# A change to a kernel

A Trainium2 kernel in raw Bass. Each change is traced through the code before it is run; then its result is given, and at the end why.

## The inputs

From the reference program:

~~~python
D_MODEL = 1024
BATCH = 1
SEQ = 1024
DEPTH = 1
D_MIX = D_MODEL
D_CONV = D_MIX // 2
CONV_GROUPS = 8
D_GLA = D_MIX - D_CONV
GLA_HEADS = 4
HEAD_V = D_GLA // GLA_HEADS
HEAD_K = HEAD_V // 2
D_GLA_K = GLA_HEADS * HEAD_K
GATE_RANK = 16
GATE_NORMALIZER = 16.0
CHUNK = 64
D_FF = 2816
CONV_WIDTH = 3
EPS = 1e-6
SPLIT_SIZES = (D_CONV, D_CONV, D_CONV,
               D_GLA_K, D_GLA_K, D_GLA, D_GLA,
               GATE_RANK, GATE_RANK)
D_IN = sum(SPLIT_SIZES)
N_MIXERS = 2
RMS_EPS = 1e-6
MLA_HEADS = 8
QK_NOPE_DIM = 128
QK_ROPE_DIM = 64
V_HEAD_DIM = 128
Q_LORA_RANK = 384
KV_LORA_RANK = 256
ROPE_THETA = 10000.0
Q_BLOCK = 128
MLA_WIDTH = MLA_HEADS * V_HEAD_DIM
MLA_QK_DIM = QK_NOPE_DIM + QK_ROPE_DIM
MLA_IN_WIDTH = Q_LORA_RANK + KV_LORA_RANK + QK_ROPE_DIM + MLA_WIDTH
HYENA_WIDTH = D_MODEL
HYENA_ORDER = 2
SHORT_CONV = 3
POS_EMB_DIM = 33
POS_BANDS = (POS_EMB_DIM - 1) // 2
FILTER_HIDDEN = 64
N_DIRS = 2
DECAY_TARGET = 1e-2
FAST_DECAY_PCT = 0.3
def setup_inputs(seed=0):
    out = dict(first_inputs(seed))
    for name, value in second_inputs(seed + 1).items():
        if name != "x":
            out[name + "_2"] = value
    return out
def setup_inputs(seed=0):
    import zlib
    import numpy as np
    out = dict(_drawn_inputs(seed))
    spreads = {}
    factors = {'gate_bias_fwd': 4.613,
     'gate_bias_bwd': 4.299,
     'l0_norm_2': 8.0,
     'l0_q_norm_2': 8.0,
     'l0_kv_norm_2': 8.0,
     'final_norm_2': 5.9}
    for name, (base, spread) in spreads.items():
        noise = np.random.default_rng([zlib.crc32(name.encode()), seed]).standard_normal(out[name].shape)
        drawn = base * np.exp(spread * noise) if base else spread * noise
        out[name] = jnp.asarray(drawn.astype(out[name].dtype))
    for name, factor in factors.items():
        out[name] = (out[name] * factor).astype(out[name].dtype)
    return out
~~~

## The kernel

This version passes the check below. Parts that the changes do not touch are left out, as marked.

~~~python
from contextlib import ExitStack
import concourse.bass as bass
from concourse import mybir
ACT = mybir.ActivationFunctionType
ALU = mybir.AluOpType
AX = mybir.AxisListType
F32 = mybir.dt.float32
F32R = mybir.dt.float32r
U8 = mybir.dt.uint8
P = 128
T = 1024
HT = 512
D = 1024
KT = D // P
TT = T // P
FF = 2816
FT = FF // P
HEADS = 4
CH = 64
NCH = T // CH
DMA = 16
# ... lines 22 to 26 left out
CT = QT + KVT
SOFT = (P + ROPE) ** -0.5
RING = 3
STG = 2
U_CONV = 13
U_OUT = 25
U_FF = 33
U_LOOP = U_FF + 4
# ... lines 35 to 37 left out
NU = 133
C_PRE, C_POST, C_FPRE, C_FPOST, C_L0, C_FIN = (KT * n for n in range(6))
C_CN = 6 * KT
C_HN = C_CN + CT
# ... lines 42 to 45 left out
NC = C_LOW + 1
def block_kernel(nc, xT, w_units, cols, w_gate, cos_t, sin_t, ident_t, mask_t, outT):
    ctx = ExitStack()
    with ctx:
        def sem(name):
            return ctx.enter_context(nc.semaphore(name))
# ... lines 52 to 56 left out
        mix = nc.dram_tensor("mix", (12 * P, T), F32, kind="Internal").ap()
# ... lines 58 to 61 left out
        col = sb("col", [P, NC])
        idn = sb("idn", [P, P])
# ... lines 64 to 69 left out
        rstd = sb("rstd", [P, T])
        root = sb("root", [P, T])
        sq = sb("sq", [P, 2, T])
        stat = sb("stat", [P, 4, 4])
        xin, = over(("xin", [P, KT, T], F32))
        spill, sgo, gc, gb, conv, prod = over(
            ("spill", [P, 3, T], F32), ("sgo", [P, T], F32), ("gc", [P, T], F32), ("gb", [P, T], F32),
            ("conv", [P, T], F32), ("prod", [P, T + 2], F32))
        qd, kd, vt, _s, scf, scb, ty, qk1 = over(
# ... lines 79 to 86 left out
        ybh, ybl, qk0, ko, kot, vv, spv1 = over(
            ("ybh", [P, 4, T], F32R), ("ybl", [P, 4, T], F32R), ("qk0", [P, 2, T], F32), ("ko", [P, T], F32),
            ("kot", [P, T], F32), ("vv", [P, 2, T], F32), ("spv1", [P, NCH, P], F32))
        pth, ptl, vh, vl, pp = over(
            ("pth", [P, TT, HT], F32R), ("ptl", [P, TT, HT], F32R), ("vh", [P, TT, 2 * P], F32R),
            ("vl", [P, TT, 2 * P], F32R), ("pp", [P, 4, T], F32))
        y3, res = over(("y3", [P, KT, T], F32), ("res", [P, KT, T], F32))
        sb("region2", [P, 16 * T])
        yah, yal, cum, m01, lr, wg = over(
            ("yah", [P, 4, T], F32R), ("yal", [P, 4, T], F32R), ("cum", [P, HEADS, T], F32),
            ("m01", [P, T], F32), ("lr", [32, T], F32), ("wg", [32, HEADS, P], F32))
        _y, _z, spv0, sc0, dec = over(
            ("pad3", [P, 8, T], F32), ("pad4", [P, HEADS, T], F32), ("spv0", [P, NCH, P], F32),
            ("sc0", [P, T], F32), ("dec", [P, 2, NCH], F32))
        _w, xr = over(("pad5", [P, 12, T], F32), ("xr", [P, 2, T], F32))
        ah, al, cc, uu = over(("ah", [P, 4, T], F32R), ("al", [P, 4, T], F32R), ("cc", [P, 2, T], F32),
                              ("uu", [P, 2, T + 2], F32))
        kph, kpl, cost, sint, cl, cq, acc = over(
            ("kph", [P, T], F32R), ("kpl", [P, T], F32R), ("cost", [P, T], F32), ("sint", [P, T], F32),
            ("cl", [P, CT, T], F32R), ("cq", [P, CT, T], F32), ("acc", [P, T], F32))
        _a, _b, knh, knl, rope, qhi = over(
            ("pad6", [P, 4, T], F32), ("pad7", [P, CT, T], F32), ("knh", [P, 2, T], F32R),
# ... lines 109 to 114 stand in the diff
            return psum[:, 2 * n:2 * n + 2, :].rearrange("p a b -> p (a b)")
        def head_parts(k):
            if k < CT:
                return ch[:, k, :], cl[:, k, :]
            if k < CT + 2:
                return knh[:, k - CT, :], knl[:, k - CT, :]
            return kph[:, :], kpl[:, :]
        def chunk_kv(c):
            q = c // 2
            return bank(4 + 2 * (c % 2) + q // 4)[:, q % 4 * P:q % 4 * P + P]
        w_loaded = [sem(f"w_loaded{i}") for i in range(STG)]
        w_high, w_split = sem("w_high"), sem("w_split")
        unit_done = sem("unit_done")
        col_in, const_in, x_in = sem("col_in"), sem("const_in"), [sem(f"x_in{k}") for k in range(KT)]
        ones_set, m01_set, pad_set = sem("ones_set"), sem("m01_set"), sem("pad_set")
        mask_set = sem("mask_set")
        h_hi, h_lo, sq_ready, sq_used = sem("h_hi"), sem("h_lo"), sem("sq_ready"), sem("sq_used")
        root_ready, rstd_ready, evac = sem("root_ready"), sem("rstd_ready"), sem("evac")
        go_silu, spilled = sem("go_silu"), [sem(f"spilled{j}") for j in range(3)]
        gate_done, gate_fn, la_ready, cum_ready = sem("gate_done"), sem("gate_fn"), sem("la_ready"), sem("cum_ready")
# ... lines 135 to 141 stand in the diff
        sc_ready, o_done, osq_ready, osum_done = sem("sc_ready"), sem("o_done"), sem("osq_ready"), sem("osum_done")
        oroot, o_norm, yb_hi, yb_lo = sem("oroot"), sem("o_norm"), sem("yb_hi"), sem("yb_lo")
        acc_step, half_sum, half_root, half_rstd = sem("acc_step"), sem("half_sum"), sem("half_root"), sem("half_rstd")
        half_tile = sem("half_tile")
        xr_in, res_scaled, res_ready, res_out = [sem("xr_in0"), sem("xr_in1")], sem("res_scaled"), sem("res_ready"), sem("res_out")
        yo_zero, up_evac, tap_sum = sem("yo_zero"), sem("up_evac"), sem("tap_sum")
        act_silu, a_mul, a_hi, a_lo = sem("act_silu"), sem("a_mul"), sem("a_hi"), sem("a_lo")
        down_done, down_evac = sem("down_done"), sem("down_evac")
        rope_in, rope_part, kp_sum, kp_hi, kp_lo = sem("rope_in"), sem("rope_part"), sem("kp_sum"), sem("kp_hi"), sem("kp_lo")
        csq_ready, cacc_step, csum_done, c_root, c_rstd = sem("csq_ready"), sem("cacc_step"), sem("csum_done"), sem("c_root"), sem("c_rstd")
        c_norm, c_hi, c_lo = sem("c_norm"), sem("c_hi"), sem("c_lo")
        gate_silu, gate_out = sem("gate_silu"), [sem(f"gate_out{j}") for j in range(3)]
        piece_done, piece_hi, piece_out = sem("piece_done"), sem("piece_hi"), sem("piece_out")
        qp_part, qp_sum, qp_hi, qp_lo = sem("qp_part"), sem("qp_sum"), sem("qp_hi"), sem("qp_lo")
        s_done, s_max, s_bias, s_exp = sem("s_done"), sem("s_max"), sem("s_bias"), sem("s_exp")
        s_inv, p_ready, t_done, pt_hi, pt_lo = sem("s_inv"), sem("p_ready"), sem("t_done"), sem("pt_hi"), sem("pt_lo")
        pv_done, og_ready = sem("pv_done"), sem("og_ready")
        gate_in, head_out = [sem(f"gate_in{g}") for g in range(2)], [sem(f"head_out{g}") for g in range(2)]
        o_in, oh_ready, ol_ready = [sem("o_in0"), sem("o_in1")], sem("oh_ready"), sem("ol_ready")
        res_in, half_done, y_scaled = [sem(f"res_in{m}") for m in range(KT)], sem("half_done"), sem("y_scaled")
        fin_half, out_half = sem("fin_half"), sem("out_half")
        fsq_ready, facc_step, fin_ready, out_done = sem("fsq_ready"), sem("facc_step"), sem("fin_ready"), sem("out_done")
        block = ctx.enter_context(nc.Block())
        def wait(eng, s, v):
            if not isinstance(v, int) or v > 0:
                eng.wait_ge(s, v)
        PIECES = (
# ... lines 169 to 171 left out
        AHEAD = ("K0", "K1", "N0", "R0")
        PAIR = len(PIECES[0]) + len(PIECES[1])
        def pieces(pair, par, step, place, last):
            base, found = pair * PAIR + (len(AHEAD) + len(PIECES[0]) * par), []
            for j, (at, where, kind, bk) in enumerate(PIECES[par]):
                if (at, where) == (step, place) and not (last and par and kind in AHEAD):
                    before = max((k + 1 for k in range(j) if PIECES[par][k][3] == bk), default=bk - 7)
                    found.append((base + j, kind, bk, base + before))
            return found
        def out_of_6(pair, par, step):
            last = max(j for j, p in enumerate(PIECES[par]) if p[0] <= step and p[3] == 6)
            return pair * PAIR + (len(AHEAD) + len(PIECES[0]) * par) + last + 1
        @block.sync
        def _(sync):
            def load(u, s, reuse):
                if reuse is not None:
                    sync.wait_ge(w_split, reuse)
# ... lines 189 to 198 stand in the diff
                sync.wait_ge(fin_half, k + 1)
                sync.dma_start(outT[k, :, 0:HT], y3[:, k, 0:HT]).then_inc(out_half, DMA)
            sync.wait_ge(out_half, KT * DMA)
        @block.gpsimd
        def _(pool):
            pool.memset(ones[:, :], 1.0)
            pool.memset(epsc[:, :], EPS).then_inc(ones_set, 1)
            pool.memset(m01[:, :], 1.0).then_inc(m01_set, 1)
            pool.wait_ge(m01_set, 1)
            chunks = m01[:, :].rearrange("p (n c) -> p n c", c=CH)
            pool.memset(chunks[0:CH, :, 0:1], 0.0).then_inc(m01_set, 1)
            pool.wait_ge(m01_set, 2)
            pool.memset(chunks[CH:P, :, CH - 1:CH], 0.0).then_inc(m01_set, 1)
            pool.wait_ge(m01_set, 3)
            def split(u, s, slot_, loaded, used):
                pool.wait_ge(w_loaded[s], loaded)
                if used is not None:
                    pool.wait_ge(unit_done, used)
                pool.tensor_tensor(wh[:, slot_], wstage[:, s], ones[:, :].unsqueeze(1).to_broadcast([P, 8, P]),
                                   ALU.mult).then_inc(w_high, 1)
# ... lines 219 to 233 stand in the diff
                pool.tensor_tensor(y3[:, k, 0:HT], y3[:, k, 0:HT], rstd[:, 0:HT], ALU.mult).then_inc(fin_half, 1)
        @block.tensor
        def _(pe):
            SPLIT = ((wh, 0), (wh, 1), (wl, 0))
            def products(out, wslot, b, x, xk, start, stop):
                for n, (w, part) in enumerate(SPLIT):
                    for half in range(2):
                        t = slice(half * HT, half * HT + HT)
                        mm = pe.matmul(out[:, t], w[:, wslot, b, :], x[part][:, xk, t],
                                       start=start and n == 0, stop=stop and n == 2)
                return mm
            def unit(out, wslot, x):
                for k in range(KT):
                    mm = products(out, wslot, k, x, k, k == 0, k == KT - 1)
                mm.then_inc(unit_done, 1)
            def first_units(wslots, n):
                for k in range(KT):
                    pe.wait_ge(h_lo, n * KT + k + 1)
                    for j, wslot in enumerate(wslots):
                        mm = products(slot(j), wslot, k, (hh, hl), k, k == 0, k == KT - 1)
                        if k == KT - 1:
                            mm.then_inc(unit_done, 1)
                    pe.wait_ge(sq_ready, n * KT + k + 1)
                    sums(slot(3), sq[:, k % 2, :], k == 0, k == KT - 1).then_inc(sq_used, 1)
# ... lines 258 to 267 left out
            pe.wait_ge(w_split, 1)
            first_units((0,), 0)
            def spilled_units(i):
                for j in range(3):
                    pe.wait_ge(w_split, i * 3 + (j + 2))
                    if isinstance(i, int):
                        if j == 2:
                            pe.wait_ge(evac, 1)
                    else:
                        pe.wait_ge(evac, i * 3 + (j - 1))
                    unit(slot((1 + j) % 3), (1 + j) % 3, H)
            spilled_units(0)
            with pe.Fori(1, 4) as i:
                spilled_units(i)
            pe.wait_ge(const_in, 3 * DMA)
            for g in range(HEADS):
                pe.wait_ge(evac, 11 + g)
                for half in range(2):
                    t = slice(half * HT, half * HT + HT)
                    mm = pe.matmul(slot((13 + g) % 3)[:, t], wg[:, g, :], lr[:, t], start=True, stop=True)
                mm.then_inc(gate_done, 1)
            with pe.Fori(0, 4) as j:
                for r in range(3):
# ... lines 291 to 330 stand in the diff
                pe.wait_ge(state_step, 30 * (h + 1))
                if h:
                    pe.wait_ge(oroot, h)
                for n in range(TT):
                    tok = slice(n * P, (n + 1) * P)
                    pe.matmul(slot(0)[:, tok], vv[:, h % 2, tok], sc[:, tok], start=n % 4 == 0, stop=False,
                              skip_group_check=True)
                    for c in (2 * n, 2 * n + 1):
                        tok = slice(c * CH, (c + 1) * CH)
# ... lines 340 to 369 stand in the diff
                t = slice(half * HT, half * HT + HT)
                for k, (x, xk) in enumerate(Y):
                    if half and k == KT // 2:
                        pe.wait_ge(acc_step, KT)
                        sum_half(0, 6)
                    for n, (w, part) in enumerate(SPLIT):
                        mm = pe.matmul(bank(4 + half), w[:, (U_FF - 1) % RING, k, :], x[part][:, xk, t],
                                       start=k == 0 and n == 0, stop=k == KT - 1 and n == 2)
                mm.then_inc(unit_done if half else half_done, 1)
            pe.wait_ge(acc_step, KT + 1)
            sum_half(1, 7)
            pe.wait_ge(w_split, U_FF + 2)
            pe.wait_ge(evac, 37)
            pe.wait_ge(half_root, 2)
            first_units((U_FF % RING, (U_FF + 1) % RING), 1)
            for j in range(2, 4):
                pe.wait_ge(w_split, U_FF + j + 1)
                if j == 3:
                    pe.wait_ge(root_ready, 2)
                unit(slot(j), (U_FF + j) % RING, H)
            def down(base, buf, groups, wslot=(U_LOOP + 4) % RING):
                pe.wait_ge(w_split, base + 2)
                pe.wait_ge(a_lo, groups * 2 + 2)
                for m in range(KT):
                    if not isinstance(groups, int) or groups or m >= 2:
# ... lines 395 to 400 left out
                    else:
                        mm.then_inc(unit_done, 2)
            def ff_group(i, d, first):
                base = i * 12 + (U_LOOP + 6 * d)
                for j in range(4):
                    pe.wait_ge(w_split, base + (j + 1))
# ... lines 407 to 414 left out
            pe.wait_ge(w_split, U_L0)
# ... lines 416 to 470 left out
            def piece(number, kind, bk, out_before, pair, par):
# ... lines 472 to 484 left out
                else:
                    for n in range(2):
                        tok = slice((2 * half + n) * P, (2 * half + n + 1) * P)
# ... lines 488 to 525 left out
            def head_pair(pair, first, last):
                for par in range(2):
                    for n in range(8):
                        scores(pair, par, n)
                        before = (pair, 0) if par else (pair - 1, 1)
# ... lines 531 to 596 left out
        def _(act):
            act.dma_start(col[:, :], cols).then_inc(col_in, DMA)
# ... lines 599 to 601 left out
            act.dma_start(idn[:, :], ident_t).then_inc(const_in, DMA)
            act.dma_start(rstd[:, 0:2 * P], mask_t).then_inc(const_in, DMA)
            def high_and_square(src, gain, n, k):
                act.activation(hh[:, k, :], src, ACT.Copy, scale=col[:, gain + k:gain + k + 1]).then_inc(h_hi, 1)
                if n * KT + k >= 2:
                    act.wait_ge(sq_used, n * KT + k - 1)
                act.activation(sq[:, k % 2, :], src, ACT.Square).then_inc(sq_ready, 1)
            def take_root(out, src, count, done, signal):
                act.activation(out, src, ACT.Sqrt, bias=epsc[:, :], scale=1.0 / count).then_inc(signal, 1)
            def half_roots(half, n, count):
                act.wait_ge(half_sum, count)
                take_root(root[:, half * HT:half * HT + HT], bank(n), D, None, half_root)
# ... lines 614 to 619 left out
            take_root(root[:, :], slot(3), D, None, root_ready)
            def spills(i):
                for j in range(3):
                    act.wait_ge(evac, i * 3 + (j + 2))
# ... lines 624 to 626 left out
                    act.dma_start(mix[bass.ds(i * (3 * P) + j * P, P), :], spill[:, j, :]).then_inc(spilled[j], DMA)
            with act.Fori(0, 4) as i:
                spills(i)
            act.wait_ge(rstd_ready, 1)
            for g in range(HEADS):
                z = sq[:, g % 2, :]
                act.wait_ge(evac, 14 + g)
                if g:
                    act.wait_ge(la_ready, g)
                act.activation(root[:, :], z, ACT.Abs).then_inc(gate_fn, 1)
                act.wait_ge(gate_fn, 3 * g + 1)
# ... lines 638 to 712 stand in the diff
                act.wait_ge(unit_done, m + (U_OUT + 1))
                act.activation(yo[:, m, :], slot((b + 1) % 3), ACT.Copy)
                if not isinstance(m, int) or m >= 2:
                    act.wait_ge(acc_step, m - 1)
                act.activation(sq[:, b % 2, :], slot((b + 1) % 3), ACT.Square).then_inc(evac, 1)
            act.wait_ge(yb_lo, HEADS)
            for m in range(KT - 1):
                out_tile(m, m)
            for half in range(2):
                t = slice(half * HT, half * HT + HT)
                act.wait_ge(*((unit_done, U_FF) if half else (half_done, 1)))
                act.activation(yo[:, KT - 1, t], bank(4 + half), ACT.Copy)
                if half == 0:
                    act.wait_ge(acc_step, KT - 2)
                act.activation(sq[:, 1, t], bank(4 + half), ACT.Square).then_inc(evac if half else half_tile, 1)
# ... lines 728 to 738 left out
            def ff_pair(p, b):
# ... lines 740 to 742 left out
                act.activation(ah[:, b, :], cc[:, 1, :], ACT.Copy).then_inc(a_hi, 1)
            ff_pair(0, 0)
            ff_pair(1, 1)
            def ff_group(i, d, first):
                for j in range(2):
                    if not first:
                        act.wait_ge(unit_done, i * 12 + (U_LOOP + 6 * d - 6 + 0))
# ... lines 750 to 814 left out
            def normalise(pair, par, n):
                c = pair * 16 + (8 * par + n)
                act.wait_ge(s_inv, c + 1)
                act.activation(pp[:, n % 4, :], pp[:, n % 4, :], ACT.Copy,
                               scale=stat[:, n % 4, 3:4]).then_inc(p_ready, 1)
# ... lines 820 to 848 left out
            def head_pair(pair, first, last):
                for par in range(2):
                    before = (pair, 0) if par else (pair - 1, 1)
# ... lines 852 to 904 left out
            for m in range(KT - 1):
# ... lines 906 to 909 left out
                act.activation(y3[:, m, :], y3[:, m, :], ACT.Copy,
                               scale=col[:, C_FIN + m:C_FIN + m + 1]).then_inc(y_scaled, 1)
            for half in range(2):
# ... lines 913 to 916 left out
                act.activation(y3[:, KT - 1, t], y3[:, KT - 1, t], ACT.Copy,
                               scale=col[:, C_FIN + KT - 1:C_FIN + KT]).then_inc(y_scaled, 1)
# ... lines 919 to 924 left out
        def _(dve):
# ... lines 926 to 952 left out
            def spills(i):
                for j in range(3):
                    dve.wait_ge(unit_done, i * 3 + (j + 2))
# ... lines 956 to 962 left out
            for g in range(HEADS):
                z = sq[:, g % 2, :]
                dve.wait_ge(gate_done, g + 1)
                dve.tensor_scalar(z, slot((13 + g) % 3), col[:, C_BIAS + g:C_BIAS + g + 1], None,
                                  ALU.add).then_inc(evac, 1)
                dve.wait_ge(gate_fn, 3 * g + 3)
                dve.scalar_tensor_tensor(z, z, 0.0, root[:, :], ALU.min, ALU.subtract).then_inc(la_ready, 1)
                dve.wait_ge(la_ready, g + 1)
                dve.tensor_tensor_scan(cum[0:CH, g, :], m01[0:CH, :], z[0:CH, :], 0.0, ALU.mult,
                                       ALU.add).then_inc(cum_ready, 1)
                dve.tensor_tensor_scan(cum[CH:P, g, ::-1], m01[CH:P, ::-1], z[CH:P, ::-1], 0.0, ALU.mult,
                                       ALU.add).then_inc(cum_ready, 1)
            dve.wait_ge(pad_set, 1)
            with dve.Fori(0, 4) as j:
                tap = lambda n: col[:, bass.ds(j * 3 + (C_CA + n), 1)]
                dve.wait_ge(unit_done, j * 3 + (U_CONV + 1))
                scaled(gc[:, :], slot(2), evac)
                dve.wait_ge(unit_done, j * 3 + (U_CONV + 2))
                scaled(prod[:, 1:T + 1], slot(0), evac)
                dve.wait_ge(evac, j * 3 + 19)
                dve.tensor_tensor(prod[:, 1:T + 1], prod[:, 1:T + 1], gc[:, :], ALU.mult).then_inc(prod_ready, 1)
                dve.wait_ge(prod_ready, j + 1)
                dve.wait_ge(conv_mid, j + 1)
                dve.scalar_tensor_tensor(conv[:, :], prod[:, 0:T], tap(0), conv[:, :], ALU.mult,
                                         ALU.add).then_inc(conv_sum, 1)
                dve.wait_ge(conv_sum, j * 3 + 1)
                dve.scalar_tensor_tensor(conv[:, :], prod[:, 2:T + 2], tap(2), conv[:, :], ALU.mult,
                                         ALU.add).then_inc(conv_sum, 1)
                dve.wait_ge(unit_done, j * 3 + (U_CONV + 3))
                scaled(gb[:, :], slot(1), evac)
                dve.wait_ge(evac, j * 3 + 20)
                dve.wait_ge(conv_sum, j * 3 + 2)
                dve.tensor_tensor(conv[:, :], conv[:, :], gb[:, :], ALU.mult).then_inc(conv_sum, 1)
                dve.wait_ge(ya_hi, j + 1)
                dve.tensor_tensor(yal[:, j, :], conv[:, :], f32(yah[:, j, :]), ALU.subtract).then_inc(ya_lo, 1)
            dve.memset(scf[:, :], 0.0)
            dve.memset(scb[:, :], 0.0)
            dve.wait_ge(unit_done, U_OUT)
            for spv in (spv0, spv1):
                dve.memset(spv[0:CH, 0, :], 0.0)
# ... lines 1003 to 1026 stand in the diff
                if h or s:
                    dve.wait_ge(sc_ready, 2 * h + s)
                dve.copy_predicated(scf[:, :], mask[:, 0, :], bank(2))
                dve.copy_predicated(scb[:, :], mask[:, 1, :], bank(3)).then_inc(sc_masked, 1)
                dve.wait_ge(sc_masked, 2 * h + s + 1)
                dve.tensor_tensor(sc[:, s * HT:(s + 1) * HT], scf[:, :], scb[:, :], ALU.add).then_inc(sc_ready, 1)
            def states(h):
                spv = (spv0, spv1)[h % 2]
                dve.wait_ge(kv_done, h + 1)
                if h >= 2:
                    dve.wait_ge(o_done, h - 1)
                for n in range(NCH - 1):
                    for way, rows, c, to in ((0, slice(0, CH), n, n + 1),
                                             (1, slice(CH, P), NCH - 1 - n, NCH - 2 - n)):
                        if n:
                            dve.wait_ge(state_step, 30 * h + 2 * (n - 1) + way + 1)
                        dve.scalar_tensor_tensor(spv[rows, to, :], spv[rows, c, :],
# ... lines 1044 to 1074 stand in the diff
                    dve.tensor_copy(out, src).then_inc(signal, 1)
                else:
                    dve.wait_ge(signal, count)
                    dve.tensor_tensor(out, out, src, ALU.add).then_inc(signal, 1)
            for m in range(KT - 1):
                dve.wait_ge(evac, 30 + m)
                add_squares(root[:, :], sq[:, m % 2, :], m, acc_step, m)
            dve.wait_ge(acc_step, KT - 1)
            for half in range(2):
                t = slice(half * HT, half * HT + HT)
                dve.wait_ge(*((evac, 37) if half else (half_tile, 1)))
                dve.tensor_tensor(root[:, t], root[:, t], sq[:, 1, t], ALU.add).then_inc(acc_step, 1)
                half_inverse(half, 1 + half)
            def residual(n, post, gain):
                for k in range(KT + 1):
                    if k < KT:
                        c = (n - 1) * KT + k
                        dve.scalar_tensor_tensor(yo[:, k, :], yo[:, k, :], col[:, post + k:post + k + 1],
                                                 rstd[:, :], ALU.mult, ALU.mult).then_inc(res_scaled, 1)
# ... lines 1094 to 1108 left out
            def ff_pair(p, b, base, between, first=0):
                tap = lambda s, n: col[:, bass.ds(p * 6 + (C_CF + 3 * s + n), 1)]
                for s in range(2):
                    dve.wait_ge(unit_done, base + (s + 1))
                    scaled(uu[:, s, 1:T + 1], slot(first + s), up_evac)
                    dve.wait_ge(up_evac, p * 2 + (s + 1))
                    dve.tensor_scalar(cc[:, s, :], uu[:, s, 1:T + 1], tap(s, 1), None, ALU.mult).then_inc(tap_sum, 1)
# ... lines 1116 to 1135 left out
            def ff_group(i, d):
                base = i * 12 + (U_LOOP + 6 * d)
# ... lines 1138 to 1265 left out
            def head_pair(pair, first, last):
                for par in range(2):
                    before = (pair, 0) if par else (pair - 1, 1)
# ... lines 1269 to 1389 left out
    same = i[:, None] // CH == i[None, :] // CH
# ... lines 1391 to 1415 left out
~~~

## The check

Each version is built for the chip and then run in the instruction-level simulator with its race detector on. The run must end, and the outputs must be finite and agree with the reference within bounds. A version can fail by a data race, a semaphore race, a deadlock, NaN or inf, wrong values, a read of memory that it has not written, or a refusal by the build. The simulator fills memory that was never written with NaN and refuses most reads of bytes that still belong to an earlier tile.

## Change 1, to the kernel above

~~~diff
--- before.py
+++ after.py
@@ -109,6 +109,7 @@
             ("knl", [P, 2, T], F32R), ("rope", [P, 2, HT], F32), ("qhi", [P, HT], F32R))
         sb("region3", [P, 15 * T + 8])
         psum = ctx.enter_context(nc.psum_tensor("psum", [P, 8, HT], F32))
+        tys = (ty, rstd)
         def bank(n):
             return psum[:, n, :]
         def slot(n):
@@ -135,7 +136,8 @@
         prod_ready, conv_mid, conv_sum = sem("prod_ready"), sem("conv_mid"), sem("conv_sum")
         ya_hi, ya_lo = sem("ya_hi"), sem("ya_lo")
         q_in, k_in, v_in, g_in = sem("q_in"), sem("k_in"), sem("v_in"), sem("g_in")
-        exp_qk, to_last, exp_last, prep_done = sem("exp_qk"), sem("to_last"), sem("exp_last"), sem("prep_done")
+        exp_q, exp_k, to_last, exp_last = sem("exp_q"), sem("exp_k"), sem("to_last"), sem("exp_last")
+        qi_ready, ki_ready = sem("qi_ready"), sem("ki_ready")
         kout_ready = sem("kout_ready")
         kt_done, vt_done, kot_ready, vv_ready = sem("kt_done"), sem("vt_done"), sem("kot_ready"), sem("vv_ready")
         kv_done, state_step, sc_done, sc_masked = sem("kv_done"), sem("state_step"), sem("sc_done"), sem("sc_masked")
@@ -189,10 +191,33 @@
                 sync.dma_start(wstage[:, s], w_units[u]).then_inc(w_loaded[s], DMA)
             for u in range(STG):
                 load(u, u, None)
-            main = (NU - STG) // STG
-            with sync.Fori(0, main) as i:
+            def pairs_of_loads(i):
                 for j in range(STG):
                     load(i * STG + STG + j, j, i * STG + 1 + j)
+            before, main = (U_OUT + RING) // STG, (NU - STG) // STG
+            with sync.Fori(0, before) as i:
+                pairs_of_loads(i)
+            def load_k(h):
+                sync.wait_ge(kout_ready, h)
+                sync.wait_ge(ki_ready, h)
+                for way in range(2):
+                    r = (2 + h // 2) * 3 * P + h % 2 * CH
+                    sync.dma_start(kd[CH * way:CH * way + CH, :], mix[r:r + CH, :]).then_inc(k_in, DMA)
+            def load_q(h):
+                sync.wait_ge(qi_ready, h)
+                for way in range(2):
+                    r = h // 2 * 3 * P + h % 2 * CH
+                    sync.dma_start(qd[CH * way:CH * way + CH, :], mix[r:r + CH, :]).then_inc(q_in, DMA)
+            for h in range(1, HEADS):
+                load_k(h)
+                sync.wait_ge(vt_done, h)
+                sync.dma_start(vt[:, :], mix[(3 * h + 1) * P:(3 * h + 2) * P, :]).then_inc(v_in, DMA)
+                load_q(h)
+            for h in range(1, HEADS):
+                sync.wait_ge(o_norm, 3 * h)
+                sync.dma_start(sgo[:, :], mix[(3 * h + 2) * P:(3 * h + 3) * P, :]).then_inc(g_in, DMA)
+            with sync.Fori(before, main) as i:
+                pairs_of_loads(i)
             for u in range(STG + main * STG, NU):
                 load(u, u % STG, u - STG + 1)
             for k in range(KT):
@@ -219,15 +244,43 @@
                 pool.wait_ge(w_high, u + 1)
                 pool.tensor_tensor(wl[:, slot_], wstage[:, s], wh[:, slot_].bitcast(F32),
                                    ALU.subtract).then_inc(w_split, 1)
-            for u in range(6):
+            def split_one(u):
                 split(u, u % STG, u % RING, DMA * (u // STG + 1), u - RING + 1 if u >= RING else None)
-            main = NU // 6
-            with pool.Fori(1, main) as i:
+            def split_six(i):
                 for j in range(6):
                     split(i * 6 + j, j % STG, j % RING, i * (3 * DMA) + DMA * (j // STG + 1),
                           i * 6 + (j - RING + 1))
-            for u in range(6 * main, NU):
-                split(u, u % STG, u % RING, DMA * (u // STG + 1), u - RING + 1)
+            for u in range(6):
+                split_one(u)
+            with pool.Fori(1, U_OUT // 6) as i:
+                split_six(i)
+            for u in range(U_OUT // 6 * 6, U_OUT + RING):
+                split_one(u)
+            for h in range(1, HEADS):
+                c3 = cum[:, h, :].rearrange("p (n c) -> p n c", c=CH)
+                ko3 = ko[:, :].rearrange("p (n c) -> p n c", c=CH)
+                pool.wait_ge(cum_ready, 2 * h + 2)
+                pool.wait_ge(kt_done, h)
+                for rows, last in ((slice(0, CH), CH - 1), (slice(CH, P), 0)):
+                    ins = pool.tensor_tensor(ko3[rows], c3[rows, :, last:last + 1].to_broadcast([CH, NCH, CH]),
+                                             c3[rows], ALU.subtract)
+                ins.then_inc(to_last, 1)
+                pool.wait_ge(k_in, 2 * DMA * (h + 1))
+                pool.wait_ge(exp_last, h + 1)
+                pool.tensor_tensor(ko[:, :], kd[:, :], ko[:, :], ALU.mult).then_inc(kout_ready, 1)
+                ki = (qk0, qk1)[h % 2][:, 1, :]
+                pool.wait_ge(exp_k, h + 1)
+                pool.tensor_tensor(ki, kd[:, :], ki, ALU.mult).then_inc(ki_ready, 1)
+            for h in range(HEADS):
+                pool.wait_ge(yb_hi, h + 1)
+                pool.tensor_tensor(ybl[:, h, :], tys[h % 2][:, :], ybh[:, h, :].bitcast(F32),
+                                   ALU.subtract).then_inc(yb_lo, 1)
+            for u in range(U_OUT + RING, (U_OUT // 6 + 1) * 6):
+                split_one(u)
+            with pool.Fori(U_OUT // 6 + 1, NU // 6) as i:
+                split_six(i)
+            for u in range(NU // 6 * 6, NU):
+                split_one(u)
             pool.wait_ge(half_rstd, 5)
             for k in range(KT):
                 pool.wait_ge(y_scaled, k + 1)
@@ -291,40 +344,39 @@
                     pe.wait_ge(w_split, j * 3 + (U_CONV + r + 1))
                     pe.wait_ge(evac, j * 3 + (15 + r))
                     unit(slot((17 + r) % 3), (U_CONV + r) % RING, H)
-            def gla_scores(h):
-                qi, ki = ((qk0, qk1)[h % 2][:, n, :] for n in range(2))
+            def gla_turn(h):
                 pe.wait_ge(kout_ready, h + 1)
                 if h:
-                    pe.wait_ge(sc_masked, 2 * h)
+                    pe.wait_ge(state_step, 30 * h)
                 else:
                     pe.wait_ge(evac, 29)
                 for n in range(TT):
-                    mm = pe.transpose(slot(1)[:, n * P:(n + 1) * P], ko[:, n * P:(n + 1) * P], idn[:, :])
+                    mm = pe.transpose(slot(2)[:, n * P:(n + 1) * P], ko[:, n * P:(n + 1) * P], idn[:, :])
                 mm.then_inc(kt_done, 1)
                 pe.wait_ge(v_in, DMA * (h + 1))
+                for n in range(TT):
+                    mm = pe.transpose(slot(3)[:, n * P:(n + 1) * P], vt[:, n * P:(n + 1) * P], idn[:, :])
+                mm.then_inc(vt_done, 1)
+            def gla_sums(h):
                 pe.wait_ge(kot_ready, h + 1)
-                for n in range(TT):
-                    mm = pe.transpose(slot(1)[:, n * P:(n + 1) * P], vt[:, n * P:(n + 1) * P], idn[:, :])
-                mm.then_inc(vt_done, 1)
                 pe.wait_ge(vv_ready, h + 1)
-                if h:
-                    pe.wait_ge(state_step, 30 * h)
                 for c in range(NCH):
                     rows = slice(CH * (c % 2), CH * (c % 2) + CH)
                     mm = pe.matmul(chunk_kv(c)[:, :], kot[rows, c // 2 * P:c // 2 * P + P],
                                    vv[rows, h % 2, c // 2 * P:c // 2 * P + P], start=True, stop=True)
                 mm.then_inc(kv_done, 1)
-                pe.wait_ge(prep_done, h + 1)
-                for s in range(2):
-                    if s:
-                        pe.wait_ge(sc_masked, 2 * h + 1)
-                    for n in range(4):
-                        tok = slice((4 * s + n) * P, (4 * s + n + 1) * P)
-                        for way in range(2):
-                            rows = slice(CH * way, CH * way + CH)
-                            mm = pe.matmul(bank(2 + way)[:, n * P:(n + 1) * P], ki[rows, tok], qi[rows, tok],
-                                           start=True, stop=True)
-                    mm.then_inc(sc_done, 1)
+            def gla_scores(h, s):
+                qi, ki = ((qk0, qk1)[h % 2][:, n, :] for n in range(2))
+                pe.wait_ge(qi_ready, h + 1)
+                pe.wait_ge(ki_ready, h + 1)
+                wait(pe, sc_masked, 2 * h + s)
+                for n in range(4):
+                    tok = slice((4 * s + n) * P, (4 * s + n + 1) * P)
+                    for way in range(2):
+                        rows = slice(CH * way, CH * way + CH)
+                        mm = pe.matmul(bank(2 + way)[:, n * P:(n + 1) * P], ki[rows, tok], qi[rows, tok],
+                                       start=True, stop=True)
+                mm.then_inc(sc_done, 1)
             def gla_output(h):
                 qi, sc, spv = (qk0, qk1)[h % 2][:, 0, :], (sc0, sq[:, 1, :])[h % 2], (spv0, spv1)[h % 2]
                 pe.wait_ge(sc_ready, 2 * h + 2)
@@ -340,30 +392,45 @@
                         mm = pe.matmul(slot(0)[:, tok], spv[:, c, :], qi[:, tok], start=False,
                                        stop=c % 8 == 7, skip_group_check=True)
                 mm.then_inc(o_done, 1)
+            def gla_norm(h):
                 pe.wait_ge(osq_ready, h + 1)
                 sums(slot(0), sq[:, 0, :]).then_inc(osum_done, 1)
-            gla_scores(0)
-            for h in range(HEADS):
-                if h + 1 < HEADS:
-                    gla_scores(h + 1)
-                gla_output(h)
             Y = [((yah, yal), k) for k in range(4)] + [((ybh, ybl), k) for k in range(4)]
-            def out_unit(m, wslot, pslot):
+            def out_unit(m, ks=range(KT)):
                 pe.wait_ge(w_split, m + (U_OUT + 1))
-                if not isinstance(m, int):
-                    pe.wait_ge(evac, m + 27)
-                for k, (x, xk) in enumerate(Y):
-                    if isinstance(m, int) and m == 0:
-                        if k == 0:
-                            pe.wait_ge(ya_lo, 4)
-                        if k >= 4:
-                            pe.wait_ge(yb_lo, k - 3)
-                    mm = products(slot(pslot), wslot, k, x, xk, k == 0, k == KT - 1)
-                mm.then_inc(unit_done, 1)
-            out_unit(0, U_OUT % RING, 1)
-            with pe.Fori(0, 2) as i:
-                for r in range(3):
-                    out_unit(i * 3 + (1 + r), (U_OUT + 1 + r) % RING, (2 + r) % 3)
+                pe.wait_ge(evac, m + 27)
+                for k in ks:
+                    x, xk = Y[k]
+                    if m < 2 and k >= 4:
+                        pe.wait_ge(yb_lo, k - 3)
+                    mm = products(slot((m + 1) % 3), (U_OUT + m) % RING, k, x, xk, k == 0, k == KT - 1)
+                if ks[-1] == KT - 1:
+                    mm.then_inc(unit_done, 1)
+            for h in range(2):
+                gla_turn(h)
+                gla_sums(h)
+                gla_scores(h, 0)
+                gla_scores(h, 1)
+            gla_output(0)
+            for h in range(HEADS - 2):
+                gla_turn(h + 2)
+                gla_sums(h + 2)
+                gla_scores(h + 2, 0)
+                gla_norm(h)
+                gla_scores(h + 2, 1)
+                gla_output(h + 1)
+            pe.wait_ge(ya_lo, 4)
+            pe.wait_ge(sc_masked, 2 * HEADS)
+            out_unit(0, range(4))
+            gla_norm(HEADS - 2)
+            gla_output(HEADS - 1)
+            out_unit(1, range(4))
+            gla_norm(HEADS - 1)
+            for ks in (range(4, KT - 1), [KT - 1]):
+                for m in range(2):
+                    out_unit(m, ks)
+            for m in range(2, KT - 1):
+                out_unit(m)
             pe.wait_ge(w_split, U_FF)
             pe.wait_ge(evac, 27 + KT - 1)
             for half in range(2):
@@ -638,75 +705,69 @@
                 act.activation(root[:, :], root[:, :], ACT.Exp, scale=-1.0).then_inc(gate_fn, 1)
                 act.wait_ge(gate_fn, 3 * g + 2)
                 act.activation(root[:, :], root[:, :], ACT.Ln, bias=1.0).then_inc(gate_fn, 1)
-            def load_qk(h):
-                for way in range(2):
-                    rows = slice(CH * way, CH * way + CH)
-                    for dst, base, s in ((qd, 0, q_in), (kd, 2, k_in)):
-                        r = (base + h // 2) * 3 * P + h % 2 * CH
-                        act.dma_start(dst[rows, :], mix[r:r + CH, :]).then_inc(s, DMA)
-            def load_v(h):
-                act.dma_start(vt[:, :], mix[(3 * h + 1) * P:(3 * h + 2) * P, :]).then_inc(v_in, DMA)
-            def load_go(h):
-                act.dma_start(sgo[:, :], mix[(3 * h + 2) * P:(3 * h + 3) * P, :]).then_inc(g_in, DMA)
             for s in spilled:
                 act.wait_ge(s, 4 * DMA)
-            load_qk(0)
-            load_v(0)
-            load_go(0)
+            for way in range(2):
+                rows = slice(CH * way, CH * way + CH)
+                act.dma_start(kd[rows, :], mix[6 * P:6 * P + CH, :]).then_inc(k_in, DMA)
+                act.dma_start(qd[rows, :], mix[0:CH, :]).then_inc(q_in, DMA)
+            act.dma_start(vt[:, :], mix[P:2 * P, :]).then_inc(v_in, DMA)
+            act.dma_start(sgo[:, :], mix[2 * P:3 * P, :]).then_inc(g_in, DMA)
             with act.Fori(0, 4) as j:
                 act.wait_ge(prod_ready, j + 1)
                 act.activation(conv[:, :], prod[:, 1:T + 1], ACT.Copy,
                                scale=col[:, bass.ds(j * 3 + (C_CA + 1), 1)]).then_inc(conv_mid, 1)
                 act.wait_ge(conv_sum, j * 3 + 3)
                 act.activation(yah[:, j, :], conv[:, :], ACT.Copy).then_inc(ya_hi, 1)
-            def decay_k(h):
+            def decay_last(h):
                 act.wait_ge(cum_ready, 2 * h + 2)
+                if h >= 2:
+                    act.wait_ge(state_step, 30 * (h - 1))
                 last = cum[:, h, :].rearrange("p (n c) -> p n c", c=CH)
                 act.activation(dec[0:CH, h % 2, :], last[0:CH, :, CH - 1], ACT.Exp, scale=1 / 16)
                 act.activation(dec[CH:P, h % 2, :], last[CH:P, :, 0], ACT.Exp, scale=1 / 16)
                 act.wait_ge(to_last, h + 1)
                 act.activation(ko[:, :], ko[:, :], ACT.Exp, scale=1 / 16).then_inc(exp_last, 1)
+            def decay_k(h):
+                act.wait_ge(*((sc_done, 2 * (h - 1)) if h >= 2 else (unit_done, U_OUT)))
+                act.activation((qk0, qk1)[h % 2][:, 1, :], cum[:, h, :], ACT.Exp, scale=-1 / 16).then_inc(exp_k, 1)
             def decay_q(h):
-                e1, e2 = ((qk0, qk1)[h % 2][:, n, :] for n in range(2))
-                if h < 2:
-                    act.wait_ge(unit_done, U_OUT)
-                act.activation(e1, cum[:, h, :], ACT.Exp, scale=1 / 16)
-                act.activation(e2, cum[:, h, :], ACT.Exp, scale=-1 / 16).then_inc(exp_qk, 1)
+                act.wait_ge(*((o_done, h - 1) if h >= 2 else (unit_done, U_OUT)))
+                act.activation((qk0, qk1)[h % 2][:, 0, :], cum[:, h, :], ACT.Exp, scale=1 / 16).then_inc(exp_q, 1)
             def turned_kv(h):
                 act.wait_ge(kt_done, h + 1)
                 if h:
                     act.wait_ge(kv_done, h)
-                act.activation(kot[:, :], slot(1), ACT.Copy).then_inc(kot_ready, 1)
-                if h + 1 < HEADS:
-                    act.wait_ge(prep_done, h + 1)
-                    load_qk(h + 1)
+                act.activation(kot[:, :], slot(2), ACT.Copy).then_inc(kot_ready, 1)
                 act.wait_ge(vt_done, h + 1)
-                act.activation(vv[:, h % 2, :], slot(1), ACT.Copy).then_inc(vv_ready, 1)
-                if h + 1 < HEADS:
-                    load_v(h + 1)
-            decay_k(0)
-            decay_q(0)
-            turned_kv(0)
-            decay_k(1)
-            decay_q(1)
+                act.activation(vv[:, h % 2, :], slot(3), ACT.Copy).then_inc(vv_ready, 1)
+            def output_high(h):
+                act.wait_ge(o_norm, 3 * h + 3)
+                act.activation(ybh[:, h, :], tys[h % 2][:, :], ACT.Copy).then_inc(yb_hi, 1)
+            for h in range(2):
+                decay_last(h)
+                decay_k(h)
+                decay_q(h)
+                turned_kv(h)
+            decay_last(2)
+            decay_k(2)
             for h in range(HEADS):
-                if h + 1 < HEADS:
-                    turned_kv(h + 1)
-                if h + 2 < HEADS:
-                    decay_k(h + 2)
-                act.wait_ge(o_done, h + 1)
-                if h:
-                    act.wait_ge(yb_lo, h)
-                act.activation(ty[:, :], slot(0), ACT.Copy)
-                act.activation(sq[:, 0, :], slot(0), ACT.Square).then_inc(osq_ready, 1)
                 if h + 2 < HEADS:
                     decay_q(h + 2)
+                    turned_kv(h + 2)
+                act.wait_ge(o_done, h + 1)
+                if h >= 2:
+                    act.wait_ge(yb_lo, h - 1)
+                act.activation(tys[h % 2][:, :], slot(0), ACT.Copy)
+                act.activation(sq[:, 0, :], slot(0), ACT.Square).then_inc(osq_ready, 1)
+                if h:
+                    output_high(h - 1)
                 act.wait_ge(osum_done, h + 1)
                 take_root(root[:, :], slot(0), P, None, oroot)
-                act.wait_ge(o_norm, 3 * h + 3)
-                act.activation(ybh[:, h, :], ty[:, :], ACT.Copy).then_inc(yb_hi, 1)
-                if h + 1 < HEADS:
-                    load_go(h + 1)
+                if h + 3 < HEADS:
+                    decay_last(h + 3)
+                    decay_k(h + 3)
+            output_high(HEADS - 1)
             for k in range(2):
                 act.dma_start(xr[:, k, :], xT[k]).then_inc(xr_in[k], DMA)
             def out_tile(m, b):
@@ -1003,24 +1064,23 @@
                 ins = dve.memset(spv[CH:P, NCH - 1, :], 0.0)
             ins.then_inc(pad_set, 1)
             dve.wait_ge(pad_set, 2)
-            def prepare_k(h):
-                c3 = cum[:, h, :].rearrange("p (n c) -> p n c", c=CH)
+            def queries(h):
+                qi = (qk0, qk1)[h % 2][:, 0, :]
+                dve.wait_ge(q_in, 2 * DMA * (h + 1))
+                dve.wait_ge(exp_q, h + 1)
+                dve.scalar_tensor_tensor(qi, qd[:, :], CH ** -0.5, qi, ALU.mult, ALU.mult).then_inc(qi_ready, 1)
+            def first_keys():
+                c3 = cum[:, 0, :].rearrange("p (n c) -> p n c", c=CH)
                 ko3 = ko[:, :].rearrange("p (n c) -> p n c", c=CH)
-                if h:
-                    dve.wait_ge(kt_done, h)
                 for rows, last in ((slice(0, CH), CH - 1), (slice(CH, P), 0)):
                     ins = dve.tensor_tensor(ko3[rows], c3[rows, :, last:last + 1].to_broadcast([CH, NCH, CH]),
                                             c3[rows], ALU.subtract)
                 ins.then_inc(to_last, 1)
-                dve.wait_ge(k_in, 2 * DMA * (h + 1))
-                dve.wait_ge(exp_last, h + 1)
+                dve.wait_ge(k_in, 2 * DMA)
+                dve.wait_ge(exp_last, 1)
                 dve.tensor_tensor(ko[:, :], kd[:, :], ko[:, :], ALU.mult).then_inc(kout_ready, 1)
-            def prepare_q(h):
-                qi, ki = ((qk0, qk1)[h % 2][:, n, :] for n in range(2))
-                dve.wait_ge(q_in, 2 * DMA * (h + 1))
-                dve.wait_ge(exp_qk, h + 1)
-                dve.scalar_tensor_tensor(qi, qd[:, :], CH ** -0.5, qi, ALU.mult, ALU.mult)
-                dve.tensor_tensor(ki, kd[:, :], ki, ALU.mult).then_inc(prep_done, 1)
+                dve.wait_ge(exp_k, 1)
+                dve.tensor_tensor(qk0[:, 1, :], kd[:, :], qk0[:, 1, :], ALU.mult).then_inc(ki_ready, 1)
             def masked(h, s):
                 sc = (sc0, sq[:, 1, :])[h % 2]
                 dve.wait_ge(sc_done, 2 * h + s + 1)
@@ -1044,31 +1104,26 @@
                                                  dec[rows, h % 2, c:c + 1], chunk_kv(c)[rows, :], ALU.mult,
                                                  ALU.add).then_inc(state_step, 1)
             def head_norm(h):
+                out = tys[h % 2][:, :]
                 dve.wait_ge(oroot, h + 1)
-                dve.reciprocal(rstd[:, :], root[:, :]).then_inc(o_norm, 1)
+                dve.reciprocal(root[:, :], root[:, :]).then_inc(o_norm, 1)
                 dve.wait_ge(o_norm, 3 * h + 1)
-                dve.tensor_tensor(ty[:, :], ty[:, :], rstd[:, :], ALU.mult).then_inc(o_norm, 1)
+                dve.tensor_tensor(out, out, root[:, :], ALU.mult).then_inc(o_norm, 1)
                 dve.wait_ge(o_norm, 3 * h + 2)
                 dve.wait_ge(g_in, DMA * (h + 1))
-                dve.scalar_tensor_tensor(ty[:, :], ty[:, :], col[:, C_HN:C_HN + 1], sgo[:, :], ALU.mult,
+                dve.scalar_tensor_tensor(out, out, col[:, C_HN:C_HN + 1], sgo[:, :], ALU.mult,
                                          ALU.mult).then_inc(o_norm, 1)
-                dve.wait_ge(yb_hi, h + 1)
-                dve.tensor_tensor(ybl[:, h, :], ty[:, :], f32(ybh[:, h, :]), ALU.subtract).then_inc(yb_lo, 1)
-            prepare_k(0)
-            prepare_q(0)
-            prepare_k(1)
-            masked(0, 0)
-            states(0)
-            masked(0, 1)
-            prepare_q(1)
+            def head_scores(h):
+                queries(h)
+                masked(h, 0)
+                states(h)
+                masked(h, 1)
+            first_keys()
+            head_scores(0)
+            head_scores(1)
             for h in range(HEADS):
-                if h + 1 < HEADS:
-                    masked(h + 1, 0)
-                    states(h + 1)
-                    masked(h + 1, 1)
                 if h + 2 < HEADS:
-                    prepare_k(h + 2)
-                    prepare_q(h + 2)
+                    head_scores(h + 2)
                 head_norm(h)
             def add_squares(out, src, m, signal, count):
                 if m == 0:
~~~

### Trace

1. Hunks in order.
- Buffers: `tys = (ty, rstd)`, so odd heads keep their output in `rstd`.
- Semaphores: `exp_qk` and `prep_done` become `exp_q`, `exp_k`, `qi_ready`, `ki_ready`.
- sync: weight loop split at `before = 14`; k, v, q and `sgo` loads for heads 1 to 3 sit between the parts.
- pool: splits 0 to 27, then `ko` and `ki` for heads 1 to 3, the `ybl` subtractions, splits 28 to 132.
- pe: transposes move to `slot(2)`, `slot(3)` (banks 4 to 7); stages reordered; out units 0 and 1 start early.
- act: loads of heads 1 to 3 removed; decays split; `output_high` deferred.
- dve: `first_keys`, `queries`; `head_norm` inverts `root` in place.

2. Weight ring. The first sync loop loads units 2 to 29; unit 29 needs `w_split >= 28`, the last split before pool's head loop. Split 27 needs `unit_done >= 25`, the last conv unit. Split 28 needs `unit_done >= 26` (out unit 0, needing `yb_lo >= 4`), and pool issues its four `yb_lo` steps first. Out units 0 to 2 use ring slots 1, 2, 0, all split already. `U_OUT // 6 = 4`: ranges 0-5, 6-23, 24-27, 28-29, 30-131, 132 leave no gap.

3. Banks 4 to 7. `gla_turn(h)` overwrites the `chunk_kv` banks behind `pe.wait_ge(state_step, 30 * h)`; h = 0 uses `evac >= 29`, the last conv evacuation. `gla_sums` waits on `kot_ready` and `vv_ready`, so both copies out have finished. PE reaches `gla_turn(2)` needing 60, and DVE's `head_scores(1)` needs only earlier PE work: no cycle.

4. Counting semaphores shared by DVE and pool. Pool's `to_last` for h = 1 follows `kt_done >= 1`, which follows DVE's `kout_ready` 1, which follows `to_last` 1. For `ki_ready`, pool's increment needs `k_in >= 64`, and `load_k(1)` waits `ki_ready >= 1`, DVE's increment. `k_in`, `q_in`, `v_in` are waited at full totals, and each next load waits on a consumer of the previous one. The increments are ordered.

5. `kd`, `qd`, `vt`, `sgo` reuse. `load_k` waits on both readers, `load_q` on `qi_ready >= h`, `vt` on `vt_done >= h`, `sgo` on `o_norm >= 3h`. Does putting `sgo` loads after `load_q(3)` deadlock? `head_norm(1)` needs `g_in >= 32`. `load_q(3)` needs `qi_ready >= 3` from `head_scores(2)`, which DVE runs before `head_norm(0)`; `vt_done >= 3` comes from `gla_turn(2)`. `load_k(3)` needs pool's h = 2 work, fed by `decay_last(2)`, `decay_k(2)` before ACT's head loop. Neither depends on `head_norm(1)`.

6. Cycle test across ACT, PE, DVE. ACT h = 0: `decay_q(2)` needs `o_done >= 1`; `turned_kv(2)` needs `gla_turn(2)`; then `osq_ready` 1, then `osum_done >= 1`. PE reaches `gla_norm(0)` after `gla_scores(2, 0)`, needing `qi_ready >= 3` and `sc_masked >= 4`, both available. `decay_k(3)` waits `sc_done >= 4`; `decay_last(3)` waits `state_step >= 60`. At h = 1, `output_high(0)` needs `o_norm >= 3`, after `head_scores(2)`, whose PE work precedes `gla_output(1)`. At h = 2, `yb_lo >= 1` needs pool past head 3, which needs only step-0 ACT work. At h = 3, `yb_lo >= 2` follows `output_high(1)` from h = 2. Every wait can be met.

7. `rstd` as `tys[1]`. First write is ACT's Copy at h = 1, after `o_done >= 2`, long after DVE's conv `scaled` evacuations (`evac >= 29` precedes PE's `gla_turn(0)`). The mask is loaded into `rstd[:, 0:2 * P]`; `mask_set` exists, but the lines that build `mask` are left out; the passing `head_norm(0)` overwrote `rstd` before `masked(2, ·)`. The next user after pool's last read is covered by `act.wait_ge(yb_lo, HEADS)` ahead of `out_tile`. Closed.

8. `root` in place. ACT's `take_root` at h+1 writes `root`, which DVE reads in `head_norm(h)` up to `o_norm` 3h+2. `output_high(h)` precedes it and waits `o_norm >= 3h+3`. Closed by that wait.

9. `sc` buffers. `masked(2, 0)` writes `sc0`, which `gla_output(0)` reads; it waits `sc_done >= 5`, from matmuls after `gla_output(0)`. The Trainium skill ("TensorE: Matmul & The Clock Gate") states that matmuls start and end in program order. `masked(3, ·)` writing `sq[:, 1]` follows `gla_output(1)` likewise. `states(h)` keeps `o_done >= h - 1`.

10. `vv[:, h % 2]`. `turned_kv(2)` overwrites what `gla_output(0)` read; `decay_q(2)` just before waits `o_done >= 1`, and for h = 3 `o_done >= 2`. `dec` is guarded by `state_step >= 30(h-1)`, and `ki` by `sc_done >= 2(h-1)`: for h = 2 the value 2 covers both score halves of head 0.

11. `slot(0)`. `gla_norm(h)` overwrites after `osq_ready`, set by the Square that follows the Copy; ScalarE's queue is strict FIFO by the Trainium skill ("PSUM — Partial Sum Buffer"), and this pair is unchanged in form. `gla_output(h)` keeps `oroot >= h`. `sq[:, 0]` is rewritten after `o_done >= h + 1`, later on PE than `gla_norm(h - 1)`.

12. Early out units. Unit 0 writes `slot(1)`, banks 2-3, behind `sc_masked >= 8`. Unit 1 writes `slot(2)`, banks 4-5, which `states(3)` reads; `gla_output(3)` just before waits `state_step >= 120`. The open groups lie in different banks, with `start` only at k = 0. `unit_done` reaches 26 then 27 in order. Unit 2 writes `slot(0)`, last read by `take_root` at h = 3; `yb_lo >= 4` follows `oroot` 4 through `head_norm(3)` and `yb_hi`. Its `evac >= 29` is already met. Unit 3 waits `evac >= 30`, the evacuation of unit 0.

13. Aliases in the first region, counted in rows of T. `spill` 0-2, `sgo` 3, `gc` 4, `gb` 5, `conv` 6, `prod` 7-8. `ybh` 0-3, `ybl` 4-7, `qk0` 8-9, `ko` 10, `kot` 11, `vv` 12-13, `spv1` 14-15. In the other overlay `qd`, `kd`, `vt` come first, then `_s`, `scf`, `scb`, `ty`, `qk1`; their shapes are left out. If the `ybh` list shared those bytes, `ybh[:, 0]` would hit `qd`; lines 79 to 86 decide this and are left out, so no finding rests on it. `output_high(0)` in any case follows `head_scores(2)` only, while `queries(3)` reads `qd` later; the region boundary is unseen.

14. Third region. `spv0` and `sc0` overlay `m01`, `lr`, `wg`, unchanged. `decay_k(0)` and `decay_k(1)` wait `unit_done >= 25` before writing `qk0`, `qk1`, as the old `decay_q` did, in ACT order after the conv loop's `conv_sum >= 12`. `first_keys` drops no wait: the old h = 0 path had none on `cum`, yet DVE reads `cum[:, 0]` after waits on `prod_ready` raised by later DVE instructions. Pool reads `cum` behind `cum_ready >= 2h+2`.

15. Pool on itself. The two subtractions write disjoint partitions, and only the second increments `to_last`. The Trainium skill ("GPSIMD Engine Reference") warns that consecutive Pool instructions are no barrier between cores, but completion needs all eight cores to signal and each core takes its instructions in turn, so the first has been passed. `ko` then passes through `exp_last`. All pool operands are SBUF with equal start partitions; `ybl` is an F32R output like `wl`.

16. Weighing. No certain fault appears in the printed lines. The riskiest new access is the early `out_unit(1, range(4))` into banks 4-5, closed by `pe.wait_ge(state_step, 30 * (h + 1))` in `gla_output(3)`. The remaining doubt is the unseen overlay of step 13 and the single increment of step 15, each a possible race. The forecast is a pass.

Verdict before the run: it passes the check (chance of passing: 72 in 100).

### Result

The version failed with a data race.

~~~text
RaceCondition: Serialization hazard (Pool instruction with Q7 core 4 reading SBUF partitions 64-79 then Pool instruction with Q7 core 0 reading SBUF partitions 64-79): the earlier instruction is Pool instruction #66 and engine Pool is only synchronized with Pool instructions through #65 when the current instruction issues; two Q7 cores both reading, or both writing, the same 16 SBUF partitions at the same time can corrupt data and hang the Pool engine (seen on trn2 hardware). Make the Pool engine wait for the earlier instruction's completion before it issues the current one.
Earlier instruction:
I-279 :  PL TensorTensor wait:S[w_high]>=28 out=[dt.float32r@wl_set:[[3072, 128], [1, 1024]]] in=[dt.float32@wstage_set+1024:[[2048, 128], [1, 1024]], dt.float32@wh_set:[[3072, 128], [1, 1024]]] op=AluOpType.subtract  update:S[w_split]++1
Current instruction:
I-283 :  PL TensorTensor out=[dt.float32@ko_set+65536:[[1024, 64], [1, 1024]]] in=[dt.float32@cum_set+263168:[[4096, 64], [64, 16], [0, 64]], dt.float32@cum_set+263168:[[4096, 64], [1, 1024]]] op=AluOpType.subtract  update:S[to_last]++1
~~~

## Trying a fix

The earlier instruction is the last split before the head loop: it waits `w_high` 28 and raises `w_split`. The current one is the second `ko3` subtraction for h = 1: offset 263168 is 64 * 4096 + 1024. Its operands start at partition 64, so its core 0 reads 64-79, which core 4 reads in the full-width split. `cum_ready` and `kt_done` do not cover that split, so moving this half-width work to Pool set off the fault. Step 15 compared only the two halves, which use the same cores. The same slip returns for h = 2 and 3: `kt_done >= h` covers the `ko` product, not the later `ki` product. A repair can wait for `w_split` 28 at h = 1 and `ki_ready` h afterwards. Waiting before the halves keeps the change; the `ko` product after them is already covered through `exp_last`.

~~~diff
--- before.py
+++ after.py
@@ -262,4 +262,5 @@
                 pool.wait_ge(cum_ready, 2 * h + 2)
                 pool.wait_ge(kt_done, h)
+                pool.wait_ge(*((ki_ready, h) if h > 1 else (w_split, U_OUT + RING)))
                 for rows, last in ((slice(0, CH), CH - 1), (slice(CH, P), 0)):
                     ins = pool.tensor_tensor(ko3[rows], c3[rows, :, last:last + 1].to_broadcast([CH, NCH, CH]),
~~~

Each wait counts the completion of Pool's immediately preceding full-width instruction, so no earlier core can still be on partitions 64-127. `ki_ready` h is DVE's one increment plus h - 1 from Pool, all issued before the wait, and `w_split` is exactly 28; later increments of both follow the wait, so neither adds a cycle or a semaphore race. The remaining risk is a second fault hidden behind this early stop, in the reordered stages or in left-out overlays. Chance of passing: 82 in 100.

The patched version passed the check.

The run confirms that the added wait removes the reported hazard and that no other fault shows in the simulator; the patched version was not run on a chip. The patch cures the fault and keeps the change whole. It orders one instruction more than the rule asks: the first half of `ko3`, whose cores match those of the preceding instruction, now waits too. Neither branch, `w_split` or `ki_ready`, was tested alone. The printed lines show no other place to mend.

## Why change 1 failed

The deciding rule comes from the message: two Q7 cores must not both read, or both write, the same 16 partitions at once, whatever the tensors, and cores are counted from the operand's start partition. Before the change these subtractions ran on DVE, so no such half-width Pool instruction followed a full-width one here. The message reports that the overlap can corrupt data and hang the Pool engine, as seen on trn2.

The trace in hindsight. Step 15 stopped short. Its sentence "The two subtractions write disjoint partitions, and only the second increments `to_last`." is true, but the step never set them against the Pool instruction before them. It cited the warning that consecutive Pool instructions are no barrier, then took for granted, without saying so, that only shared data matters and that a core keeps its partitions when an instruction starts at partition 64.

The printed code held a hint: `pool.wait_ge(m01_set, 2)` before the memset of `chunks[CH:P, ...]` and `pool.wait_ge(m01_set, 3)` after it fence the only earlier Pool instruction starting at 64, although the preceding memset writes partitions 0-63.

Of the doubts in step 16, the unseen overlay of step 13 and the single increment of step 15 both remain in the patched version, which passes. Step 16's statement that no certain fault appears in the printed lines, its forecast of a pass and its choice of `out_unit(1, range(4))` as the riskiest new access were wrong: the fault lay in the printed pool subtractions.

To carry over. When an instruction moves onto GpSimd, compare the start partitions of its operands with those of the Pool instructions before and after it, whatever tensors they touch. Where different cores would both read, or both write, the same partitions, check that a completion wait separates the two instructions.
